# A change to a kernel

A Trainium2 kernel in raw Bass. Each change is traced through the code before it is run; then its result is given, and at the end why.

## The inputs

From the reference program:

~~~python
D_MODEL = 1024
BATCH = 1
SEQ = 128
DEPTH = 1
DEC_BATCH = 1
DEC_SEQ = 1024
PAST_LEN = 128
GRID_W = 64
HEAD_DIM = 64
ATTN_WIDTH = D_MODEL // 2
N_HEADS = ATTN_WIDTH // HEAD_DIM
N_KV_HEADS = max(N_HEADS // 4, 1)
Q_PER_KV = N_HEADS // N_KV_HEADS
KV_WIDTH = N_KV_HEADS * HEAD_DIM
CONV_WIDTH = D_MODEL - ATTN_WIDTH
CONV_K = 3
WINDOW = 128
BLOCK = 128
ROPE_BASE = 10000.0
AXIS_DIM = HEAD_DIM // 2
N_FREQ = AXIS_DIM // 2
N_GROUPS = 4
EXPERTS_PER_GROUP = 8
N_EXPERTS = N_GROUPS * EXPERTS_PER_GROUP
TOP_K = 2
D_EXPERT = D_MODEL // 4
IN_WIDTH = ATTN_WIDTH + 2 * KV_WIDTH + 3 * CONV_WIDTH
EPS = 1e-6
NEG = -1e30
SCALE = HEAD_DIM ** -0.5
kernel_name = "hybrid_swa_shortconv_hmoe_diffusion_step"
_drawn_inputs = setup_inputs
def setup_inputs(seed: int = 0) -> dict:
    key = jax.random.key(seed)
    ks = jax.random.split(key, 32)
    f32 = jnp.float32
    def nrm(k, shape, scale):
        return jax.random.normal(k, shape, f32) * scale
    L, D = DEPTH, D_MODEL
    return {
        "x_prompt": nrm(ks[0], (BATCH, SEQ, D), 1.0),
        "x_sample": nrm(ks[1], (DEC_BATCH, DEC_SEQ, D), 1.0),
        "cache_k": nrm(ks[2], (DEC_BATCH, DEPTH, PAST_LEN, N_KV_HEADS, HEAD_DIM), 1.0),
        "cache_v": nrm(ks[3], (DEC_BATCH, DEPTH, PAST_LEN, N_KV_HEADS, HEAD_DIM), 1.0),
        "c": nrm(ks[4], (DEC_BATCH, D), 1.0),
        "c_ctx": nrm(ks[5], (D,), 1.0),
        "w_mod": nrm(ks[6], (L, D, 6 * D), 0.5 * D ** -0.5),
        "b_mod": nrm(ks[7], (L, 6 * D), 0.02),
        "norm1_g": 1.0 + nrm(ks[8], (L, D), 0.02),
        "w_in": nrm(ks[9], (L, D, IN_WIDTH), D ** -0.5),
        "conv_w": nrm(ks[10], (L, CONV_K, CONV_WIDTH), CONV_K ** -0.5),
        "conv_b": nrm(ks[11], (L, CONV_WIDTH), 0.02),
        "sink": nrm(ks[12], (L, N_HEADS), 0.5),
        "attn_out_g": 1.0 + nrm(ks[13], (L, ATTN_WIDTH), 0.02),
        "conv_out_g": 1.0 + nrm(ks[14], (L, CONV_WIDTH), 0.02),
        "w_o": nrm(ks[15], (L, ATTN_WIDTH + CONV_WIDTH, D), (ATTN_WIDTH + CONV_WIDTH) ** -0.5),
        "norm2_g": 1.0 + nrm(ks[16], (L, D), 0.02),
        "w_coarse": nrm(ks[17], (L, D, N_GROUPS), D ** -0.5),
        "b_coarse": nrm(ks[18], (L, N_GROUPS), 0.01),
        "w_fine": nrm(ks[19], (L, D, N_EXPERTS), D ** -0.5),
        "b_fine": nrm(ks[20], (L, N_EXPERTS), 0.01),
        "w_gate": nrm(ks[21], (L, N_EXPERTS, D, D_EXPERT), D ** -0.5),
        "w_up": nrm(ks[22], (L, N_EXPERTS, D, D_EXPERT), D ** -0.5),
        "w_down": nrm(ks[23], (L, N_EXPERTS, D_EXPERT, D), D_EXPERT ** -0.5),
        "final_g": 1.0 + nrm(ks[24], (D,), 0.02),
    }
def setup_inputs(seed=0):
    import zlib
    import numpy as np
    out = dict(_drawn_inputs(seed))
    spreads = {}
    factors = {'norm1_g': 3.063,
     'conv_b': 8.0,
     'sink': 64.0,
     'attn_out_g': 8.0,
     'conv_out_g': 5.815,
     'norm2_g': 3.738,
     'b_coarse': 6.193,
     'b_fine': 8.0,
     'final_g': 8.106,
     'cache_k': 8.0,
     'cache_v': 8.0}
    for name, (base, spread) in spreads.items():
        noise = np.random.default_rng([zlib.crc32(name.encode()), seed]).standard_normal(out[name].shape)
        drawn = base * np.exp(spread * noise) if base else spread * noise
        out[name] = __import__('jax').numpy.asarray(drawn.astype(out[name].dtype))
    for name, factor in factors.items():
        out[name] = (out[name] * factor).astype(out[name].dtype)
    return out
~~~

## The kernel

This version passes the check below. Parts that the changes do not touch are left out, as marked.

~~~python
import concourse.bass as bass
from concourse import mybir
from contextlib import ExitStack
import numpy as np
P = 128
D = 1024
KD = D // P
N_LAT, N_CTX = 1024, 128
T = N_LAT + N_CTX
NT = T // P
NB = N_LAT // P
HD = 64
# ... lines 13 to 16 left out
GROUPS, PER_GROUP = 4, 8
NE = GROUPS * PER_GROUP
TOPK = 2
FE = 256
NROUTE = GROUPS + NE
# ... lines 22 to 30 left out
def build(nc, a):
# ... lines 32 to 50 left out
    def spread(ap, n):
        return ap.unsqueeze(2).to_broadcast([ap.shape[0], ap.shape[1], n])
# ... lines 53 to 59 left out
    mod_rows = nc.dram_tensor("mod_rows", (2, 3 * D), F32, kind="Internal").ap()
    mod_g2 = nc.dram_tensor("mod_g2", (1, 2 * D), F32, kind="Internal").ap()
    with root:
        sb = allocator(root)
        PS = root.enter_context(nc.psum_tensor("PS", [P, 8, 512], F32))
        ident = sb("ident", [P, P])
# ... lines 66 to 68 left out
        logits = sb("logits", [P, NT, NROUTE])
        before = sb("before", [P, P])
# ... lines 71 to 73 left out
        ones = sb("ones", [P, P])
# ... lines 75 to 81 left out
        cat = sb24("cat", [P, KD, T])
        HALF, FC = KD // 2 * 2 * FE, FE // P
# ... lines 84 to 169 left out
        s_table = sem("s_table")
# ... lines 171 to 173 left out
        s_turned = sem("s_turned")
# ... lines 175 to 190 left out
        s_sinkcol = sem("s_sinkcol")
# ... lines 192 to 200 left out
        with ExitStack() as st:
# ... lines 202 to 267 left out
            def att_sync(sp):
# ... lines 269 to 291 left out
                sp.dma_start(ident[:], a["ident"]).then_inc(s_ident, 16)
# ... lines 293 to 317 left out
                for n in range(4, IN_CHUNKS):
# ... lines 319 to 322 left out
                    if n == 8:
                        sp.dma_start(cosT, a["cos"]).then_inc(s_table, 16)
                        sp.dma_start(sinT, a["sin"]).then_inc(s_table, 16)
                        sp.dma_start(ck_raw, a["cache_k"]).then_inc(s_table, 16)
# ... lines 327 to 329 left out
                sp.dma_start(neg_sink[:], a["sink"].to_broadcast([P, H])).then_inc(s_sink, 16)
# ... lines 331 to 339 left out
            def att_gpsimd(pool):
                for n in range(2):
                    pool.wait_ge(s_wi[n], 16)
                    pool.tensor_scalar(w_hi[n][:], w_raw[n][:], 1.0, 1.0, ALU.mult,
                                       ALU.mult).then_inc(s_whi, 1)
# ... lines 345 to 362 left out
                pool.tensor_tensor(gained[64:96, :, :], folded[64:96, :, :], gain,
                                   ALU.mult).then_inc(s_folding, 1)
                pool.wait_ge(s_folding, 1)
                pool.tensor_tensor(folded[64:96, :, :], gained[64:96, :, :], gain,
                                   ALU.add).then_inc(s_folding, 1)
# ... lines 368 to 374 left out
                def gain_rows(c):
                    pool.wait_ge(s_wo[c % 2], 16 * (c // 2 + 1))
                    pool.wait_ge(s_wohi, c + 1)
                    pool.tensor_scalar(wo_raw[c % 2][:], wo_raw[c % 2][:], out_g[:, c:c + 1], 1.0,
                                       ALU.mult, ALU.mult).then_inc(s_wog, 1)
                def low_rows(c, half):
                    cols = slice(half * 512, half * 512 + 512)
# ... lines 382 to 399 left out
            def att_scalar(act):
# ... lines 401 to 414 left out
                def high(n):
                    act.wait_ge(s_wi[n % 2], 16 * (n // 2 + 1))
                    act.wait_ge(s_proj, n - 1)
                    act.activation(w_hi[n % 2][:], w_raw[n % 2][:], ACT.Copy).then_inc(s_whi, 1)
# ... lines 419 to 430 left out
                def shift_high(half):
                    act.wait_ge(s_mcol, half + 3)
                    act.activation(h_hi[:, 4 * half:4 * half + 4, T:T + 2],
                                   PS[:, 6 + half, 0:8].rearrange("p (k c) -> p k c", c=2),
                                   ACT.Copy).then_inc(s_shifthi, 1)
# ... lines 436 to 468 left out
                def evict(s, out):
                    b = taken_a[0] % 2
                    act.activation(bias_a[:, b, :], shift_of(s), ACT.Copy).then_inc(s_abias, 1)
# ... lines 472 to 495 left out
                for n in range(NCONV, IN_CHUNKS + 1):
# ... lines 497 to 500 left out
                    if n > NCONV:
# ... lines 502 to 504 left out
                        elif n == 14:
                            act.wait_ge(s_rope, 1)
                            act.wait_ge(s_turned, 1)
                        elif n == 15:
                            act.wait_ge(s_turned, 4)
# ... lines 510 to 521 left out
                def take(m):
# ... lines 523 to 529 left out
                    act.activation(pT[b % 2][:, 0:n, 0, j, :], PS[:, 4, 0:n * P].rearrange(
                        "p (c q) -> p c q", q=P), ACT.Copy).then_inc(s_pTs[0], 1)
# ... lines 532 to 535 left out
                for s in range(NSTEP + 2):
# ... lines 537 to 543 left out
                    if s == NSTEP - QG:
                        act.wait_ge(s_o, 1)
                        act.activation(cat_hi[0][:], tile(cat, 0), ACT.Copy).then_inc(s_chi, 1)
                    if s == NSTEP - 2:
                        act.wait_ge(s_wolo, 2 * KD)
                        act.activation(csq[:], tile(cat, 0), ACT.Square).then_inc(s_csq, 1)
                    if s == NSTEP - 1:
                        act.activation(unread[:], eps_col[:], ACT.Sqrt)
            def att_vector(dve):
                dve.memset(c_pad[:], 0.0).then_inc(s_fill, 1)
                dve.memset(eps_col[:], EPS).then_inc(s_fill, 1)
                dve.memset(ones[:], 1.0).then_inc(s_fill, 1)
                dve.memset(modA[:], 0.0).then_inc(s_fill, 1)
                def norm(t):
# ... lines 558 to 563 left out
                    dve.tensor_scalar(xn[b][:], xs[:, t, :], ssq[b][:, 0:1], None,
                                      ALU.mult).then_inc(s_xn, 1)
# ... lines 566 to 574 left out
                def mod_row(s, bank):
                    dve.wait_ge(s_gemv, s + 1)
                    dve.tensor_tensor(modA[:, s * 512:s * 512 + 512], PS[:, bank, :],
                                      modA[:, s * 512:s * 512 + 512], ALU.add).then_inc(s_modp, 1)
                def scales(half):
                    dve.wait_ge(s_mcol, half + 1)
                    mcol = PS[:, 6 + half, 0:8].rearrange("p (k c) -> p c k", c=2)
                    ks = slice(4 * half, 4 * half + 4)
# ... lines 583 to 589 left out
                def h_head(k):
                    dve.wait_ge(s_hhi, k + 1)
                    dve.scalar_tensor_tensor(h_lo[:, k, 0:HEAD], cat[:, k, 0:HEAD],
                                             s1[:, 0, k:k + 1], raw(h_hi[:, k, 0:HEAD]),
                                             ALU.mult, ALU.subtract).then_inc(s_hlo, 1)
                def h_tail(k):
                    for c, tok in TAILS:
                        dve.wait_ge(s_hhb, 2 * k + c + 1)
                        dve.scalar_tensor_tensor(h_lo[:, k, tok], cat[:, k, tok],
                                                 s1[:, c, k:k + 1], raw(h_hi[:, k, tok]),
                                                 ALU.mult, ALU.subtract).then_inc(s_hlb, 1)
                def shift_low(half):
                    dve.wait_ge(s_shifthi, half + 1)
                    ks = slice(4 * half, 4 * half + 4)
# ... lines 604 to 654 left out
                def keep_pair(p):
                    dve.wait_ge(s_gemv2, p + 1)
                    dst = mods[:, p * 512:p * 512 + 512]
                    dve.tensor_tensor(dst, PS[:, 6, :], dst, ALU.add).then_inc(s_modp2, 1)
# ... lines 659 to 684 left out
                for n in range(2, NCONV):
# ... lines 686 to 694 left out
                    if n % 3 == 2:
# ... lines 696 to 700 left out
                        for m, (lo, hi, off, w) in enumerate([
# ... lines 702 to 705 left out
                            dve.scalar_tensor_tensor(
                                y_sb[:, lo:hi], u_sb[:, lo + off:hi + off], w,
                                y_sb[:, lo:hi], ALU.mult, ALU.add).then_inc(s_tap, 1)
# ... lines 709 to 714 left out
                def rope(c, dst):
# ... lines 716 to 721 left out
                    dve.tensor_tensor(dst[:, 0:N_LAT], work[1][:, 0:N_LAT],
                                      work[2][:, 0:N_LAT], ALU.add).then_inc(s_rope, 1)
                def rope_half(h):
                    cols = slice(h * 512, h * 512 + 512)
# ... lines 726 to 736 left out
                def turned_values(part):
                    dve.wait_ge(s_turned, part + 2)
# ... lines 739 to 747 left out
                dve.wait_ge(s_table, 48)
                rope(0, kT)
                dve.wait_ge(s_turned, 1)
# ... lines 751 to 764 left out
                dve.tensor_scalar(neg_sink[:], neg_sink[:], -1.0, None, ALU.mult
                                  ).then_inc(s_sinkcol, 1)
                dve.wait_ge(s_sinkcol, 1)
                dve.tensor_copy(scores[:, :, 0:1], neg_sink[:].unsqueeze(2)
                                ).then_inc(s_sinkcol, 1)
                dve.wait_ge(s_sinkcol, 2)
# ... lines 771 to 826 left out
            def att_tensor(pe):
                def turn(t):
# ... lines 829 to 833 left out
                    cols = xn[t % 2][:].rearrange("p (q k) -> p k q", k=KD)
# ... lines 835 to 938 left out
                def turn_keys():
                    pe.wait_ge(s_raw, 1)
                    pe.wait_ge(s_modp2, 3)
                    pe.wait_ge(s_table, 48)
                    pe.transpose(PS[:, 6, 0:P], work[0][:, N_LAT:T], ident[:])
                    pe.transpose(PS[:, 6, P:2 * P], ck_raw, ident[:]).then_inc(s_turned, 1)
                def turn_values(part):
# ... lines 946 to 953 left out
                    last.then_inc(s_turned, 1)
# ... lines 955 to 1050 left out
        s_p4 = sem("s_p4")
# ... lines 1052 to 1062 left out
        s_main = sem("s_main")
        s_att = sem("s_att")
        s_comb = sem("s_comb")
        s_gm = sem("s_gm")
        s_x2 = sem("s_x2")
        s_xsq = sem("s_xsq")
# ... lines 1069 to 1074 stand in the diff
        s_h2Tc = sem("s_h2Tc")
        s_route = sem("s_route")
        s_logit = sem("s_logit")
        s_rexp = sem("s_rexp")
        s_rdve = sem("s_rdve")
        s_both = sem("s_both")
# ... lines 1081 to 1109 left out
        with ExitStack() as st:
            sb4 = allocator(st, "right")
# ... lines 1112 to 1117 left out
            rows = sb4("rows", [P, 2, 3, D])
# ... lines 1119 to 1121 left out
            xt = [sb4(f"xt{i}", [P, D]) for i in range(2)]
            h2_0 = sb4("h2_0", [P, D])
            csq = sb4("csq", [P, KD, P])
            h2 = [h2_0, sb4("h2_1", [P, D])]
            h2T = sb4("h2T", [P, KD, P])
            w_rt = sb4("w_rt", [P, KD, P // 2])
            b_rt = sb4("b_rt", [P, NROUTE])
            att = sb4("att", [P, D])
            mix = sb4("mix", [P, D])
            gstd = sb4("gstd", [P, 2])
            grs = sb4("grs", [P, 2])
            xss = sb4("xss", [P, 5])
            unread = sb4("unread", [P, 1])
            erm = sb4("erm", [P, 2, NE])
            cmax, csum, grp, v0, v1, ex, e01 = [sb4(f"per_tile{i}", [P, NT]) for i in range(7)]
            gates = sb4("gates", [P, TOPK, NT])
            ce = sb4("ce", [P, NT, GROUPS])
            ci = sb4("ci", [P, 3, GROUPS])
            fm = sb4("fm", [P, 3, NE])
            eq = sb4("eq", [P, TOPK, 3, NE])
            oh = sb4("oh", [P, TOPK, NT, NE])
            both = sb4("both", [P, NT, NE])
            run = sb4("run", [P, NT + 1, NE])
            near = sb4("near", [P, TOPK, 5, P])
# ... lines 1146 to 1152 stand in the diff
            PLACE_AT = [0, 2, 0, 2]
            ATT_BANKS, CONV_BANKS = PS[:, 0:2, :], PS[:, 2:4, :]
            HALF_COLS = [slice(0, 512), slice(512, 1024)]
            HALF_CHUNKS = [slice(0, KD // 2), slice(KD // 2, KD)]
            halves = (lambda ap: ap.rearrange("p (a n) -> p a n", a=2))
            def tile(ap, t):
                return ap[:, :, t * P:(t + 1) * P]
            def chunks(ap):
                return ap.rearrange("p (k n) -> p k n", n=P)
            def mix_sync(sp):
# ... lines 1163 to 1167 left out
                def load(t):
                    if t >= 2:
                        sp.wait_ge(s_x2, t - 1)
                    sp.dma_start(xt[t % 2][:], a["x_all"][:, t, :]).then_inc(s_xt[t % 2], 16)
                def store(t):
                    sp.wait_ge(s_h2, t + 1 + (t == LAST))
                    sp.dma_start(h2_rows[t * P:(t + 1) * P, :], h2[t % 2][:]
                                 ).then_inc(s_h2out[t % 2], 16)
                def spread_rows(c):
                    sp.dma_start(rows[:, c, :, :].rearrange("p v n -> p (v n)"),
                                 mod_rows[c:c + 1, 0:3 * D].to_broadcast([P, 3 * D])
# ... lines 1179 to 1182 left out
                sp.dma_start(er[:], a["erow"].rearrange("a e -> (a e)").unsqueeze(0)
                             .to_broadcast([P, 2 * NE]).rearrange("p (a e) -> p a e", a=2)
                             ).then_inc(s_p5, 16)
                sp.dma_start(before[:], a["before"]).then_inc(s_p5, 16)
                sp.dma_start(row_id[:], a["row_id"]).then_inc(s_p5, 16)
                sp.dma_start(slot_id[:], a["slot_id"]).then_inc(s_p5, 16)
                sp.wait_ge(s_pv, NB)
# ... lines 1190 to 1195 stand in the diff
                spread_rows(1)
                for t in range(LAST):
                    if t + 2 < NT:
                        load(t + 2)
                    store(t)
# ... lines 1201 to 1204 left out
                store(LAST)
                load_d(0)
                load_gu(2, 0)
            def mix_gpsimd(pool):
                def fold_squares(t):
                    pool.wait_ge(s_csq, t + 1)
                    four = csq[:].rearrange("p (g c) n -> p g c n", g=2)
                    pool.tensor_tensor(four[:, :, 0:2, :], four[:, :, 0:2, :],
                                       four[:, :, 2:4, :], ALU.add).then_inc(s_folded, 1)
                    pool.wait_ge(s_folded, 2 * t + 1)
                    pool.tensor_tensor(four[:, :, 0, :], four[:, :, 0, :],
                                       four[:, :, 1, :], ALU.add).then_inc(s_folded, 1)
# ... lines 1217 to 1224 stand in the diff
                pool.wait_ge(s_h2out[0], 16 * 5)
                pool.wait_ge(s_h2out[1], 16 * 4)
                pool.wait_ge(s_tab, 2)
                for n in range(3):
                    pool.indirect_dma_start(
# ... lines 1230 to 1232 left out
            def mix_scalar(act):
                def prepare(t):
                    act.wait_ge(s_o, t + 1)
                    act.activation(csq[:], tile(cat, t), ACT.Square).then_inc(s_csq, 1)
                    if t > 1:
                        prepare_high(t)
                def prepare_high(t):
                    act.activation(cat_hi[t % 2][:], tile(cat, t), ACT.Copy).then_inc(s_chi, 1)
# ... lines 1241 to 1246 left out
                def exps_coarse(b):
                    t0, n = GROUP_TILES[b]
                    act.wait_ge(s_rdve, 2 * b + 1)
                    act.activation(ce[:, t0:t0 + n, :], ce[:, t0:t0 + n, :], ACT.Exp
                                   ).then_inc(s_rexp, 1)
                def exps_fine(b):
                    t0, n = GROUP_TILES[b]
                    act.wait_ge(s_rdve, 2 * b + 2)
                    act.activation(ex[:, t0:t0 + n], v1[:, t0:t0 + n], ACT.Exp
                                   ).then_inc(s_rexp, 1)
                def turned(t):
                    act.wait_ge(s_h2T, t + 1)
                    if t:
                        act.wait_ge(s_route, t)
                    act.activation(h2T[:].rearrange("p (a k) n -> p a (k n)", a=2), PS[:, 4:6, :],
                                   ACT.Copy).then_inc(s_h2Tc, 1)
# ... lines 1263 to 1265 left out
                def body(t):
# ... lines 1267 to 1275 left out
                    act.wait_ge(s_x2, t + 1)
                    if t:
                        act.wait_ge(s_xr, t)
                    act.activation(chunks(att[:]), tile(cat, t), ACT.Square,
                                   accum_out=xss[:, 0:1]).then_inc(s_xsq, 1)
                    act.wait_ge(s_xsq, t + 1)
                    root(eps_col[:], xss[:, 0:1], t)
# ... lines 1283 to 1287 left out
                def last_att(i):
                    act.wait_ge(s_main, NT + i)
                    act.wait_ge(s_grs, NT)
                    act.wait_ge(s_comb, LAST)
                    act.activation(att[:, HALF_COLS[i]], PS[:, i, :], ACT.Copy,
                                   scale=grs[:, 0:1]).then_inc(s_att, 1)
                def last_square(i):
                    act.wait_ge(s_x2, NT + i)
                    act.wait_ge(s_xr, LAST)
# ... lines 1297 to 1307 stand in the diff
                act.wait_ge(s_pv, NB + 1)
                prepare_high(1)
                group_std(0)
                for t in range(LAST):
                    body(t)
                last_att(0)
# ... lines 1314 to 1325 stand in the diff
                exps_fine(3)
            def mix_vector(dve):
                chain.eng = dve
                link = chain.link
                def low(t):
                    dve.wait_ge(s_chi, t + 1)
                    if t >= 2:
                        dve.wait_ge(s_main, t - 1)
                    dve.tensor_tensor(cat_lo[t % 2][:], tile(cat, t), raw(cat_hi[t % 2][:]),
# ... lines 1335 to 1340 left out
                def combine(t, c, n, conv, cols, ks):
                    dve.wait_ge(s_att, n + 1)
                    if n:
                        dve.wait_ge(s_x2, n)
                    dve.scalar_tensor_tensor(conv[0], conv[1], grs[:, 1:2], conv[2],
                                             ALU.mult, ALU.add).then_inc(s_comb, 1)
# ... lines 1347 to 1352 left out
                    dve.tensor_tensor(tile(cat, t)[:, ks, :], chunks(mix[:, cols]),
                                      chunks(xt[t % 2][:, cols]), ALU.add).then_inc(s_x2, 1)
                def modulate(t, c, n, cols, ks):
                    dve.wait_ge(s_xr, t + 1)
                    dve.scalar_tensor_tensor(chunks(h2[t % 2][:, cols]), tile(cat, t)[:, ks, :],
                                             xss[:, 2:3], chunks(rows[:, c, 2, cols]),
                                             ALU.mult, ALU.mult).then_inc(s_h2a, 1)
                    dve.wait_ge(s_h2a, n + 1)
                    dve.tensor_tensor(h2[t % 2][:, cols], h2[t % 2][:, cols], rows[:, c, 1, cols],
                                      ALU.add).then_inc(s_h2, 1)
                def reciprocal_root(t):
                    dve.wait_ge(s_xstd, t + 1)
                    dve.reciprocal(xss[:, 2:3], xss[:, 1:2]).then_inc(s_xr, 1)
                    if t >= 2:
                        dve.wait_ge(s_h2out[t % 2], 16 * (t // 2))
                        dve.wait_ge(s_h2T, t - 1)
                def body(t):
# ... lines 1370 to 1372 left out
                    if t == 1:
                        dve.wait_ge(s_p4, 32)
                    if t:
                        logit(t - 1, 7)
                    reciprocal_root(t)
                    modulate(t, 0, t, slice(0, D), slice(0, KD))
                    group_rs(t + 1)
# ... lines 1380 to 1385 stand in the diff
                    return row.unsqueeze(1).to_broadcast([P, n, row.shape[1]])
                def lowest(out, values, best, numbers, t0, n, scratch):
                    if n == 1:
                        link(dve.scalar_tensor_tensor(scratch, values, best[:, t0:t0 + 1],
                                                      rep(numbers, 1), ALU.is_equal, ALU.mult))
                    else:
                        link(dve.tensor_tensor(scratch, values, spread(best[:, t0:t0 + n],
                                                                       numbers.shape[1]),
                                               ALU.is_equal))
                        link(dve.tensor_tensor(scratch, scratch, rep(numbers, n), ALU.mult))
                    link(dve.tensor_reduce(out[:, t0:t0 + n], scratch, AX, ALU.min))
                def choose(b):
                    t0, n = GROUP_TILES[b]
                    dve.wait_ge(s_logit, t0 + n)
                    tiles = slice(t0, t0 + n)
                    coarse, fine = logits[:, tiles, 0:GROUPS], logits[:, tiles, GROUPS:]
                    f, q = fm[:, 0:n, :], eq[:, 0, 0:n, :]
                    link(dve.tensor_reduce(cmax[:, tiles], coarse, AX, ALU.max))
                    dve.tensor_tensor(ce[:, tiles, :], coarse, spread(cmax[:, tiles], GROUPS),
                                      ALU.subtract).then_inc(s_rdve, 1)
# ... lines 1406 to 1417 left out
                    dve.tensor_tensor(both[:, tiles, :], oh[:, 0, tiles, :], oh[:, 1, tiles, :],
                                      ALU.add).then_inc(s_both, 1)
                    dve.tensor_tensor(v1[:, tiles], v1[:, tiles], v0[:, tiles], ALU.subtract
                                      ).then_inc(s_rdve, 1)
# ... lines 1422 to 1464 left out
                def add_table(b):
# ... lines 1466 to 1469 left out
                    else:
                        dve.wait_ge(s_tabread, b)
                        dve.tensor_tensor(tabacc[:], PS[:, 7, TABLE:TABLE + 2 * NE], tabacc[:],
                                          ALU.add).then_inc(s_tabread, 1)
# ... lines 1474 to 1491 left out
                for t in range(LAST):
                    body(t)
                def last_combine(i):
                    combine(LAST, 1, LAST + i,
                            (mix[:, HALF_COLS[i]], PS[:, 2 + i, :], att[:, HALF_COLS[i]]),
                            HALF_COLS[i], HALF_CHUNKS[i])
                last_combine(0)
                slots(2)
                weigh(4, 2, 2)
                dve.wait_ge(s_xsq, NT)
# ... lines 1502 to 1514 stand in the diff
                dve.wait_ge(s_tabread, 2)
                dve.wait_ge(s_tabps, 3)
                link(dve.tensor_tensor(tot[:], PS[:, 1, 0:NE], tabacc[:, 0:NE], ALU.add))
                dve.tensor_scalar(no_slot[:], tot[:], 0.0, float(BIG), ALU.is_equal, ALU.mult
                                  ).then_inc(s_empty, 1)
                dve.wait_ge(s_empty, 1)
                dve.scalar_tensor_tensor(tab[:], tot[:], -1.0, no_slot[:], ALU.add, ALU.add
# ... lines 1522 to 1557 left out
            def square_sums(pe, t):
# ... lines 1559 to 1562 left out
                for g in range(2):
                    last = pe.matmul(PS[:, 6 if t else 7, g * P:(g + 1) * P], csq[:, 4 * g, :],
                                     ones[:],
                                     start=True, stop=True)
                last.then_inc(s_sums, 1)
            def mix_tensor(pe):
# ... lines 1569 to 1576 left out
                def turn_chunks(t, ks):
                    for k in ks:
                        last = pe.transpose(PS[:, 4 + k // 4, (k % 4) * P:(k % 4 + 1) * P],
                                            h2[t % 2][:, k * P:(k + 1) * P], ident[:])
                    last.then_inc(s_h2T, 1)
                def turn(t):
                    pe.wait_ge(s_h2, t + 1)
# ... lines 1584 to 1597 stand in the diff
                    flat = both[:, t0:t0 + n, :].rearrange("p t e -> p (t e)")
                    pe.matmul(PS[:, 7, WITHIN:WITHIN + n * NE], before[:], flat,
                              start=True, stop=True)
                    pe.matmul(PS[:, 7, TOTALS:TOTALS + n * NE], ones[:], flat,
                              start=True, stop=True).then_inc(s_prefix, 1)
                def placed(o, b, part, first=True, final=True):
                    t0, n = GROUP_TILES[b]
                    pe.wait_ge(s_match, b + 1)
                    for k in range(TOPK):
                        for i in range(n):
                            last = pe.matmul(
                                o, near[:, k, PLACE_AT[b] + i, :],
# ... lines 1610 to 1613 left out
                def keep_busy(count, bank):
                    for i in range(count):
                        pe.matmul(PS[:, bank, :], ident[:], cat[:, 0:4, 0:P], start=True, stop=True)
                def body(t):
                    if t:
                        main(t)
                    if 0 < t < LAST:
                        square_sums(pe, t + 1)
                    if t >= 2:
                        pe.wait_ge(s_logit, t - 1)
# ... lines 1624 to 1629 left out
                    if t in (4, 6):
                        b = (t - 4) // 2
                        pe.wait_ge(s_gate, b + 1)
                        placed(PS[:, 7, TABLE:TABLE + 2 * NE], b, slice(0, 2)
                               ).then_inc(s_tabps, 1)
                    if t == 1:
                        pe.wait_ge(s_p4, 32)
                    if t:
# ... lines 1638 to 1656 stand in the diff
                pe.matmul(PS[:, 0, 0:3 * NE], before[:], three, start=True, stop=False)
                pe.matmul(by_tile, ident[:], run[:, 6:7, :].to_broadcast([P, 3, NE]),
                          start=False, stop=False)
                pe.matmul(by_tile[:, 1:3, :], ones[:], both[:, 6:7, :].to_broadcast([P, 2, NE]),
                          start=False, stop=False)
                pe.matmul(PS[:, 0, 2 * NE:3 * NE], ones[:], both[:, 7, :], start=False, stop=True)
                pe.matmul(PS[:, 0, 3 * NE:6 * NE], ones[:], three, start=True, stop=True
# ... lines 1664 to 1673 stand in the diff
        s_p7, p7_base = s_sink, 32
        s_turnx = sem("s_turnx")
        s_front, front_base = s_xT, NT
        s_fronthi, fronthi_base = s_kept, 5
        s_frontlo, frontlo_base = s_keptd, 4
# ... lines 1679 to 1717 left out
        with ExitStack() as st:
# ... lines 1719 to 1762 left out
            with nc.Block() as block:
                @block.sync
                def _(sp):
# ... lines 1766 to 1774 left out
                    sp.dma_start(g2row[:].rearrange("p c n -> p (c n)"),
                                 mod_g2.to_broadcast([P, 2 * D])).then_inc(s_g2row, 16)
# ... lines 1777 to 1779 left out
                    sp.dma_start(fg[:], a["final_g"].to_broadcast([P, D])).then_inc(s_p7, 16)
# ... lines 1781 to 1818 left out
                def _(pool):
# ... lines 1820 to 1875 left out
                    for t in POOL_SUMS:
                        pool.wait_ge(s_yt[t], yt_base + 16)
                        pool.tensor_tensor(yt[:, t, 0, :], yt[:, t, 0, :], yt[:, t, 1, :],
                                           ALU.add).then_inc(s_psum, 1)
                @block.scalar
                def _(act):
# ... lines 1882 to 1901 left out
                    def turned(n):
# ... lines 1903 to 1908 left out
                        act.activation(aT_hi[:, n % 2, :], PS[:, 2, n % 2 * FE:n % 2 * FE + P],
                                       ACT.Copy).then_inc(s_aThi, 1)
                    def down_high(n):
# ... lines 1912 to 1914 left out
                        act.activation(wd_hi[:], w_d[:, n % 3, 0:D], ACT.Copy).then_inc(s_dhi, 1)
# ... lines 1916 to 1924 left out
                    act.activation(xT_hi[:, 0, 0:4, :].rearrange("p k n -> p (k n)"), PS[:, 3, :],
                                   ACT.Copy).then_inc(s_fronthi, 1)
                    act.wait_ge(s_turnx, 1)
                    act.activation(xT_hi[:, 0, 4:8, :].rearrange("p k n -> p (k n)"), PS[:, 4, :],
                                   ACT.Copy).then_inc(s_xhi, 1)
# ... lines 1930 to 1954 left out
                    act.activation(held_hi, yrows[:, HELD % 2, :], ACT.Copy).then_inc(s_yhi, 1)
                    def one_round(r):
                        def one_expert(e, m):
# ... lines 1958 to 1966 left out
                            act.activation(aT[:, 0, :, :], PS[:, 2, 0:FE].rearrange(
                                "p (c n) -> p c n", c=FC), ACT.Copy).then_inc(s_aT, 1)
# ... lines 1969 to 1983 left out
                def _(dve):
# ... lines 1985 to 2015 left out
                    def out(n):
                        dve.wait_ge(s_blend, n + 1)
                        dve.wait_ge(s_down, n + 1)
                        dve.tensor_tensor(halves(yrows[:, n % 2, :]), PS[:, 5:7, :],
                                          halves(yrows[:, n % 2, :]), ALU.mult).then_inc(s_y, 1)
# ... lines 2021 to 2024 left out
                    def read_table(done):
                        dve.wait_ge(s_tabps, done + 2)
                        dve.tensor_scalar(empty[:], PS[:, 7, 0:NE], 0.0, float(BIG), ALU.is_equal,
                                          ALU.mult).then_inc(s_empty, 1)
                        dve.wait_ge(s_empty, done)
                        dve.scalar_tensor_tensor(tab[:], PS[:, 7, 0:NE], -1.0, empty[:], ALU.add,
                                                 ALU.add).then_inc(s_tab, 1)
# ... lines 2032 to 2082 left out
                    def one_round(r):
# ... lines 2084 to 2090 left out
                        def one_expert(e, m):
# ... lines 2092 to 2110 left out
                            dve.tensor_scalar(yrows[:, 0, :], g2row[:, 0, :], onot[:], octx[:],
                                              ALU.mult, ALU.add).then_inc(s_blend, 1)
                            dve.wait_ge(s_blend, NE + m + 1)
                            dve.wait_ge(s_down, NE + m + 1)
                            dve.tensor_tensor(halves(yrows[:, 0, :]), PS[:, 5:7, :],
                                              halves(yrows[:, 0, :]), ALU.mult).then_inc(s_y, 1)
# ... lines 2117 to 2131 left out
                    def finish(i, t):
# ... lines 2133 to 2135 left out
                        dve.scalar_tensor_tensor(yt[:, t, 0, :], yt[:, t, 0, :], fss[:, t, 2:3],
                                                 fg[:], ALU.mult, ALU.mult).then_inc(s_fin, 1)
                    dve.wait_ge(s_p7, p7_base + 16)
                    dve.wait_ge(s_yt[DVE_SUM], yt_base + 16)
                    dve.tensor_tensor(yt[:, DVE_SUM, 0, :], yt[:, DVE_SUM, 0, :],
                                      yt[:, DVE_SUM, 1, :], ALU.add).then_inc(s_dsum, 1)
# ... lines 2142 to 2147 left out
                def _(pe):
# ... lines 2149 to 2151 left out
                    def turn_x(n):
# ... lines 2153 to 2155 left out
                        cols = xrows[:, n % 3, :].rearrange("p (q k) -> p k q", k=KD)
# ... lines 2157 to 2162 left out
                    def products(o, hi, lo, x, h):
                        for k in range(4):
                            cols = slice(k * 2 * FE, (k + 1) * 2 * FE)
# ... lines 2166 to 2181 left out
                    def turn_a(n):
# ... lines 2183 to 2185 left out
                        cols = act_a[:].rearrange("p (q c) -> p c q", c=FC)
# ... lines 2187 to 2190 left out
                    def down(n):
# ... lines 2192 to 2195 left out
                        for half in range(2):
                            cols = slice(D + half * 512, D + half * 512 + 512)
# ... lines 2198 to 2201 left out
                        for half in range(2):
                            cols = slice(half * 512, half * 512 + 512)
# ... lines 2204 to 2236 left out
                    def one_round(r):
                        pe.wait_ge(s_match, 2 * r + PLACED + 2)
                        table()
                        def one_expert(e, m):
                            pe.wait_ge(s_gx[0], 16 * LAP + 16 * m + 16)
                            cols = xrows[:, 0, :].rearrange("p (q k) -> p k q", k=KD)
# ... lines 2243 to 2260 left out
                            for half in range(2):
                                for c in range(FC):
                                    cols = slice(c * D + half * 512, c * D + half * 512 + 512)
# ... lines 2264 to 2286 left out
                    def from_held(i, t, first):
                        pe.wait_ge(s_heldhot, heldhot_base + t + 1)
                        pe.wait_ge(s_ylo, ylo_base + 1)
                        for half in range(2):
                            cols = slice(half * 512, half * 512 + 512)
# ... lines 2292 to 2310 left out
def kernel(**inputs):
# ... lines 2312 to 2314 left out
    def cols(v, n=P):
# ... lines 2316 to 2349 left out
    free, before, after = np.zeros((P, P)), np.where(m >= q, 0, NEG), np.where(m <= q, 0, NEG)
# ... lines 2351 to 2391 left out
~~~

## The check

Each version is built for the chip and then run in the instruction-level simulator with its race detector on. The run must end, and the outputs must be finite and agree with the reference within bounds. A version can fail by a data race, a semaphore race, a deadlock, NaN or inf, wrong values, a read of memory that it has not written, or a refusal by the build. The simulator fills memory that was never written with NaN and refuses most reads of bytes that still belong to an earlier tile.

## Change 1, to the kernel above

~~~diff
--- before.py
+++ after.py
@@ -1069,6 +1069,9 @@
         s_xstd = sem("s_xstd")
         s_xr = sem("s_xr")
         s_h2a = sem("s_h2a")
+        s_cols, cols_base = s_table, 48
+        s_prep, prep_base = s_turned, 4
+        s_xg, xg_base = s_sinkcol, 2
         s_h2 = sem("s_h2")
         s_h2out = [sem(f"s_h2out{i}") for i in range(2)]
         s_h2T = sem("s_h2T")
@@ -1146,7 +1149,13 @@
             tot = sb4("tot", [P, NE])
             no_slot = sb4("no_slot", [P, NE])
             countf = sb4("countf", [P, 1])
-            TABLE, WITHIN, TOTALS = 2 * NE, 4 * NE, 7 * NE
+            w_gain = sb4("w_gain", [P, KD, P // 2])
+            gain_col = sb4("gain_col", [P, KD])
+            shift_col = sb4("shift_col", [P, KD])
+            rbias = sb4("rbias", [P, NROUTE])
+            shift_T = near[:].rearrange("p a b n -> p (a b) n")[:, 0:KD, :]
+            gain_diag = xt[1][:].rearrange("p (k n) -> p k n", n=P)
+            TABLE, WITHIN, TOTALS, BIAS = 2 * NE, 4 * NE, 7 * NE, 12 * NE
             LAST = NT - 1
             PLACED = 4
             GROUP_TILES = [(0, 2), (2, 2), (4, 2), (6, 3)]
@@ -1190,6 +1199,10 @@
                 sp.dma_start(b_rt[:], a["b_route"].to_broadcast([P, NROUTE])).then_inc(s_p4, 16)
                 sp.wait_ge(s_clear4, 1)
                 sp.dma_start(w_rt[:, :, 0:NROUTE], a["w_route"]).then_inc(s_p4, 16)
+                for v, col in ((1, shift_col), (2, gain_col)):
+                    sp.dma_start(col[:], mod_rows[1, v * D:(v + 1) * D].rearrange(
+                        "(k p) -> p k", p=P), allow_slow_non_contiguous=True
+                        ).then_inc(s_cols, 16)
                 sp.wait_ge(s_pv, NB + 1)
                 load(0)
                 load(1)
@@ -1217,8 +1230,18 @@
                 fold_squares(0)
                 pool.wait_ge(s_pv, NB)
                 pool.memset(w_rt[:], 0.0).then_inc(s_clear4, 1)
+                pool.wait_ge(s_p4, 32)
+                pool.wait_ge(s_cols, cols_base + 32)
+                pool.tensor_tensor(shift_T, ones[:].unsqueeze(1).to_broadcast([P, KD, P]),
+                                   spread(shift_col[:], P), ALU.mult).then_inc(s_prep, 1)
                 for t in range(1, NT):
                     fold_squares(t)
+                    if t == 3:
+                        pool.tensor_tensor(w_gain[:], w_rt[:], spread(gain_col[:], P // 2),
+                                           ALU.mult).then_inc(s_prep, 1)
+                pool.wait_ge(s_x2, LAST)
+                pool.tensor_tensor(gain_diag, ident[:].unsqueeze(1).to_broadcast([P, KD, P]),
+                                   spread(gain_col[:], P), ALU.mult).then_inc(s_prep, 1)
                 pool.wait_ge(s_h2, LAST)
                 pool.memset(xrows[:], 0.0).then_inc(s_xclear, 1)
                 pool.wait_ge(s_xclear, 1)
@@ -1297,11 +1320,11 @@
                     act.activation(chunks(att[:, HALF_COLS[i]]), tile(cat, LAST)[:, HALF_CHUNKS[i], :],
                                    ACT.Square, accum_out=xss[:, 3 * i:3 * i + 1]
                                    ).then_inc(s_xsq, 1)
-                def last_turned(i):
-                    act.wait_ge(s_h2T, NT + i)
+                def last_turned():
+                    act.wait_ge(s_h2T, NT)
                     act.wait_ge(s_route, LAST)
-                    act.activation(h2T[:, HALF_CHUNKS[i], :].rearrange("p k n -> p (k n)"),
-                                   PS[:, 4 + i, :], ACT.Copy).then_inc(s_h2Tc, 1)
+                    act.activation(h2T[:, HALF_CHUNKS[0], :].rearrange("p k n -> p (k n)"),
+                                   PS[:, 4, :], ACT.Copy).then_inc(s_h2Tc, 1)
                 def high(h):
                     act.wait_ge(s_wgu[0][h], 16)
                     act.activation(gu_hi0[:, h, :], w_gu[:, 0, h, :], ACT.Copy).then_inc(s_hi, 1)
@@ -1314,12 +1337,11 @@
                 turned(LAST - 1)
                 last_square(0)
                 last_att(1)
+                last_turned()
                 last_square(1)
                 act.wait_ge(s_xsq, NT + 1)
                 act.wait_ge(s_bias, 1)
                 root(xss[:, 4:5], xss[:, 3:4], LAST)
-                last_turned(0)
-                last_turned(1)
                 exps_coarse(3)
                 high(0)
                 high(1)
@@ -1380,6 +1402,9 @@
                     meanwhile(t)
                 def logit(t, bank):
                     dve.wait_ge(s_route, t + 1)
+                    if t == 1:
+                        dve.tensor_tensor(rbias[:], PS[:, bank, BIAS:BIAS + NROUTE], b_rt[:],
+                                          ALU.add)
                     dve.tensor_tensor(logits[:, t:t + 1, :], PS[:, bank:bank + 1, 0:NROUTE],
                                       b_rt[:].unsqueeze(1), ALU.add).then_inc(s_logit, 1)
                 def rep(row, n):
@@ -1502,13 +1527,23 @@
                 dve.tensor_scalar(xss[:, 4:5], xss[:, 0:1], 1.0 / D, float(EPS),
                                   ALU.mult, ALU.add).then_inc(s_bias, 1)
                 last_combine(1)
+                dve.wait_ge(s_h2T, NT + 1)
+                dve.wait_ge(s_route, LAST)
+                dve.tensor_copy(h2T[:, HALF_CHUNKS[1], :].rearrange("p k n -> p (k n)"),
+                                PS[:, 5, :]).then_inc(s_h2Tc, 1)
                 reciprocal_root(LAST)
-                for i in range(2):
-                    modulate(LAST, 1, LAST + i, HALF_COLS[i], HALF_CHUNKS[i])
                 logit(LAST - 1, 7)
                 place(2)
-                logit(LAST, 6)
+                dve.wait_ge(s_route, NT)
+                dve.wait_ge(s_xr, NT)
+                dve.scalar_tensor_tensor(logits[:, LAST, :], PS[:, 6, 0:NROUTE], xss[:, 2:3], rbias[:],
+                                         ALU.mult, ALU.add).then_inc(s_logit, 1)
                 choose(3)
+                dve.wait_ge(s_xg, xg_base + 1)
+                for i, cols in enumerate(HALF_COLS):
+                    dve.scalar_tensor_tensor(h2[LAST % 2][:, cols], PS[:, 4 + i, :], xss[:, 2:3],
+                                             rows[:, 1, 1, cols], ALU.mult, ALU.add
+                                             ).then_inc(s_h2, 1)
                 dve.wait_ge(s_prefix, 4)
                 own_slot(6, 3, PS[:, 0, 0:3 * NE].rearrange("p (t e) -> p t e", e=NE))
                 place(3)
@@ -1584,14 +1619,24 @@
                     if t:
                         pe.wait_ge(s_h2Tc, t)
                     turn_chunks(t, range(KD))
-                def route_chunks(bank, ks):
-                    for k in ks:
-                        last = pe.matmul(PS[:, bank, 0:P // 2], h2T[:, k, :], w_rt[:, k, :],
+                def route_chunks(o, rows_T, w):
+                    for k in range(KD):
+                        last = pe.matmul(o, rows_T[:, k, :], w[:, k, :],
                                          start=k == 0, stop=k == KD - 1)
                     return last
+                def turn_last(i):
+                    pe.wait_ge(s_x2, NT + i)
+                    for k in range(4 * i, 4 * i + 4):
+                        last = pe.transpose(PS[:, 4 + i, (k % 4) * P:(k % 4 + 1) * P],
+                                            tile(cat, LAST)[:, k, :], ident[:])
+                    last.then_inc(s_h2T, 1)
                 def route(t):
                     pe.wait_ge(s_h2Tc, t + 1)
-                    route_chunks(7, range(KD)).then_inc(s_route, 1)
+                    last = route_chunks(PS[:, 7, 0:P // 2], h2T, w_rt)
+                    if t == 1:
+                        pe.wait_ge(s_prep, prep_base + 1)
+                        last = route_chunks(PS[:, 7, BIAS:BIAS + P // 2], shift_T, w_rt)
+                    last.then_inc(s_route, 1)
                 def prefix(b):
                     t0, n = GROUP_TILES[b]
                     pe.wait_ge(s_both, b + 1)
@@ -1638,19 +1683,20 @@
                         route(t - 1)
                 for t in range(NT):
                     body(t)
+                turn_last(0)
                 pe.wait_ge(s_comb, NT)
-                keep_busy(4, 0)
-                for i in range(2):
-                    pe.wait_ge(s_h2, NT + i)
-                    turn_chunks(LAST, range(4 * i, 4 * i + 4))
+                keep_busy(1, 0)
+                turn_last(1)
                 pe.wait_ge(s_gstd, NT)
-                for i in range(2):
-                    pe.wait_ge(s_h2Tc, NT + i)
-                    last = route_chunks(6, range(4 * i, 4 * i + 4))
-                last.then_inc(s_route, 1)
+                pe.wait_ge(s_prep, prep_base + 3)
+                pe.wait_ge(s_h2Tc, NT + 1)
+                route_chunks(PS[:, 6, 0:P // 2], h2T, w_gain).then_inc(s_route, 1)
+                for k in range(KD):
+                    last = pe.matmul(PS[:, 4 + k // 4, (k % 4) * P:(k % 4 + 1) * P], h2T[:, k, :],
+                                     gain_diag[:, k, :], start=True, stop=True)
+                last.then_inc(s_xg, 1)
                 pe.wait_ge(s_comb, NT + 1)
-                pe.wait_ge(s_rdve, 7)
-                keep_busy(5, 3)
+                keep_busy(4, 3)
                 pe.wait_ge(s_both, 4)
                 three = both[:, 6:9, :].rearrange("p t e -> p (t e)")
                 by_tile = PS[:, 0, 0:3 * NE].rearrange("p (t e) -> p t e", e=NE)
@@ -1664,10 +1710,11 @@
                           ).then_inc(s_prefix, 1)
                 placed(PS[:, 1, 0:NE], 2, slice(0, 1), final=False)
                 placed(PS[:, 1, 0:NE], 3, slice(0, 1), first=False).then_inc(s_tabps, 1)
+                keep_busy(3, 3)
                 pe.wait_ge(s_gate, 4)
                 placed(PS[:, 2, 0:NE], 2, slice(1, 2), final=False)
                 placed(PS[:, 2, 0:NE], 3, slice(1, 2), first=False).then_inc(s_gatesum, 1)
-                keep_busy(4, 3)
+                keep_busy(2, 3)
         stack34.close()
         s_pass = sem("s_pass")
         s_g2row = sem("s_g2row")
~~~

### Trace

1. Hunks in order.
- Aliases: `s_cols` = `s_table` base 48, `s_prep` = `s_turned` base 4, `s_xg` = `s_sinkcol` base 2.
- Tiles: new `w_gain`, `gain_col`, `shift_col`, `rbias`; `shift_T` views `near`, `gain_diag` views `xt[1]`; `BIAS = 12 * NE`.
- sp: two column DMAs from `mod_rows` row 1.
- pool: three products, each incrementing `s_prep`.
- act: `last_turned` handles bank 4 only and moves before `last_square(1)`.
- DVE: `rbias` in `logit(1, 7)`; bank 5 copied to `h2T`; last logits and last `h2` rebuilt from banks 6, 4, 5.
- PE: `turn_last`, a bias product in `route(1)`, the routing with `w_gain`, a diagonal product, changed `keep_busy` counts, `s_rdve` wait removed.

2. Semaphore bases. `s_table` gets three 16s in the attention part, so 48; the new DMAs take it to 80, and pool waits 48+32. `s_turned` gets 1 from `turn_keys` and one per values part; the waits `part + 2` and act's 4 fit a total of 4. `s_sinkcol` has two printed increments and a wait for 2. Could an old wait meet a new increment? The new DMAs follow `sp.wait_ge(s_clear4, 1)`, and pool clears only after `s_pv` ≥ NB, when the table, key and value work feeding those products is over. `s_prep` and `s_xg` follow later still. Later aliases of these names, if any, are in left-out lines.

3. Algebra. `modulate` uses `rows[:, c, 2]` as gain and `rows[:, c, 1]` as shift; the DMAs read v=2 into `gain_col` and v=1 into `shift_col`, in `(k p) -> p k`, which is the chunk layout of `h2T`. `combine` leaves x2 in `tile(cat, LAST)[:, k, :]` with tokens on partitions, so `turn_last` puts features on partitions. The logits become rstd · (x2·gain·w) + (shift·w + b). The diagonal product gives x2·gain per token, then rstd and shift. Both equal the old formulas.

4. Bank 7 layout. BIAS is 384, width 64, ending at 448. TOTALS begins at 224 and with n=3 ends at 320, so nothing overlaps. The second group's start in `route(1)` clears the bank's written bits, as the Trainium skill's PSUM page states, but not data. The 0:64 group has already finished, so its values stay.

5. Bank 7 readers. PE body(2) waits `s_logit` ≥ 1 before `route(1)`. DVE's `logit(1, 7)` waits `s_route` ≥ 2, reads BIAS without an increment, then reads 0:36 and increments `s_logit`. Can PE overwrite BIAS's bank too soon? Body(3) waits `s_logit` ≥ 2, carried by the instruction after the `rbias` write. VectorE's queue is strict FIFO in that same page, and later `choose` makes DVE wait on `s_logit` itself, so the final read of `rbias` sits behind a completed later instruction.

6. `shift_T` over `near`. It covers 8 of the 10 [P, P] slices. PE reads it in `route(1)` after `s_prep` ≥ 5. `choose(0)` waits `s_logit` ≥ 2, which needs `s_route` ≥ 2, hence the read is done before matches for group 0 can follow. The body of `place` is left out. Operands `ones`, `ident` and the columns are SBUF, which GpSimd may read.

7. `near` and the new columns as memory. They are written after `s_pv` ≥ NB, while `load(0)` waits for NB+1. Could these bytes still belong to attention tiles? The attention layout and the allocator are left out, so no overlap can be shown. `w_rt` and `b_rt`, printed neighbours, are likewise written at NB. This stays an open risk. Growth is 2048+32+32+144 = 2256 bytes; the total cannot be formed.

8. Pool order. After `s_clear4`, pool waits `s_p4` 32 and `s_cols` 80. sp issues all of those after `s_clear4` without waiting on pool again, so there is no cycle. `w_gain` at t=3 is behind the same waits. `gain_diag` waits `s_x2` ≥ 8: combine(7), the last reader of `xt[1]`, has completed, and tile 8 uses `xt[0]`.

9. Tail on PE. Body(8) ran `route(7)`, waiting `s_h2Tc` ≥ 8, so banks 4 and 5 are evacuated before `turn_last(0)`. That waits `s_x2` ≥ 9 and takes `s_h2T` to 9. `keep_busy(1, 0)` waits `s_comb` ≥ 9, which follows the act read of bank 0. `turn_last(1)` waits `s_x2` ≥ 10 and gives `s_h2T` 10.

10. Tail on act and DVE: a cycle? act runs `last_square(0)`, `last_att(1)`, then `last_turned`, needing `s_h2T` 9 and `s_route` 8. DVE's `last_combine(1)` needs `s_att` 10 from `last_att(1)`, already ahead. DVE then waits `s_h2T` 10, copies bank 5 and increments `s_h2Tc`. act proceeds to `last_square(1)` and `root`, giving `s_xstd` 9 for `reciprocal_root`. Every wait points backward. Act and DVE may increment `s_h2Tc` in either order, but PE waits for 10, which needs both. `route(7)`'s wait for 8 precedes them, since both wait `s_route` ≥ 8; that wait also protects `h2T` from overwrite.

11. PE then waits `s_gstd` 9 (bank 6 sums read), `s_prep` 7 and `s_h2Tc` 10. Routing writes bank 6; DVE waits `s_route` 9 and `s_xr` 9. The diagonal product writes banks 4 and 5 after both evacuations, and DVE waits `s_xg` 3. No engine pair meets in one bank.

12. Removed `modulate` waits: `s_xr` is replaced by the explicit `dve.wait_ge(s_xr, NT)`; `s_h2a` covered a dropped intermediate. `reciprocal_root(8)` waits `s_h2out[0]` ≥ 64 and `s_h2T` ≥ 7, so `h2[0]` is free. `s_h2` ends at 10, what `store(LAST)` asks. The wait for row set 1 of `rows` is not printed, nor was it in `modulate`.

13. Removed `pe.wait_ge(s_rdve, 7)` guarded only filler matmuls; bank 3's last read is covered by `s_comb` ≥ 10, and `s_both` 4 still guards the prefix. `keep_busy(3, 3)` and `keep_busy(2, 3)` touch bank 3 only. Their last position matches the old last call.

14. `mod_rows` ordering: the wait ahead of the first row load is in left-out lines; whether it covers row 1 is not visible. Rows for both conditions come from one tensor, and nothing printed shows a gap.

15. Weighing: no printed line yields a certain failure. The riskiest new access is the early pool write to `near`: its first reader is closed by `pe.wait_ge(s_prep, prep_base + 1)`, its later overwrite by `dve.wait_ge(s_logit, t0 + n)`, while its overlap with attention memory stays unseen. A pass is forecast, with a data race as the main alternative.

Verdict before the run: it passes the check (chance of passing: 70 in 100).

### Result

The version passed the check. It also gave the right result on a Trainium2 chip.

## Why change 1 passed

A near version was refused by the build:

~~~text
ValueError: Your last dimension for mod_rows ap.ap=[[1, 128], [128, 8]] isn't contiguous! This results in O(n) DMAs for 1 element each. Fix or silence with `dma_start(..., allow_slow_non_contiguous=True)` or `with nc.allow_non_contiguous_dma(reason=...)`, which add [1, 1] padding
  line 2433, in kernel: build(nc, a)
  line 1810, in build: @block.sync
  line 1813, in _: mix_sync(sp)
  line 1203, in mix_sync: sp.dma_start(col[:], mod_rows[1, v * D:(v + 1) * D].rearrange(
~~~

From that version to this one:

~~~diff
--- before.py
+++ after.py
@@ -1202,5 +1202,6 @@
                 for v, col in ((1, shift_col), (2, gain_col)):
                     sp.dma_start(col[:], mod_rows[1, v * D:(v + 1) * D].rearrange(
-                        "(k p) -> p k", p=P)).then_inc(s_cols, 16)
+                        "(k p) -> p k", p=P), allow_slow_non_contiguous=True
+                        ).then_inc(s_cols, 16)
                 sp.wait_ge(s_pv, NB + 1)
                 load(0)
~~~

The easiest place to break is the new load of `shift_col` and `gain_col`. Its source is `mod_rows[1, v * D:(v + 1) * D].rearrange("(k p) -> p k", p=P)`: neighbouring partitions are one element apart, and the eight values of one partition are 128 apart.

The near version's message prints exactly that pattern, `[[1, 128], [128, 8]]`, and refuses it because the last dimension is not contiguous. The two versions differ only in `allow_slow_non_contiguous=True`, which the message itself names as a way to silence the check. The deciding rule is the builder's and comes from the message: in a raw Bass kernel like this one, a DMA's strided last dimension must be accepted explicitly.

The Trainium skill's DMA page says such a dimension lowers to one descriptor per element, so the cost is speed. Each load moves 1024 single elements. Over 16 engines that is 64 each, plus the completion descriptor, far below 65,535. Pool uses the columns only after `pool.wait_ge(s_cols, cols_base + 32)`, the full count of both loads.

The rescheduled tail holds as well: `pe.wait_ge(s_h2Tc, NT + 1)` needs both evacuations before banks 4 and 5 are rewritten. The run and the chip result agree.

The trace in hindsight. The forecast was right. Steps 8 to 12 carried it: their counts of 80, 9, 10 and 7 agree with the code. One detail of step 8 is false: sp does not issue all of those loads after `s_clear4`, since the `b_rt` load, which gives 16 of the 32 on `s_p4`, stands before `sp.wait_ge(s_clear4, 1)`; that there is no cycle still holds. The gap is an omission: steps 1 to 3 name the column DMAs and their `(k p) -> p k` layout, yet none tests whether a last dimension of step 128 is legal for the builder, and step 15 picks the write to `near` as riskiest. Steps 2, 6, 7 and 14 rested partly on left-out lines: later aliases, the body of `place`, the attention layout, and the wait before row 1 of `mod_rows`. The pass shows no failure from any of them in the checked run; the lines themselves remain unseen.

To carry over. When a change adds a DMA whose rearranged DRAM side has a strided last dimension, check that the call carries the builder's explicit permission, and count one descriptor per element against the per-engine limit.
